# A change to a kernel

A Trainium2 kernel in Tile for eight cores. Each change is traced through the code before it is run; then its result is given, and at the end why.

## The inputs

From the reference program:

~~~python
D_MODEL = 1024
BATCH = 1
SEQ = 1024
DEPTH = 1
A_WIDTH = D_MODEL // 2
A_HEAD = 64
A_HEADS = A_WIDTH // A_HEAD
A_DECAY_RANK = 64
A_ICLR_RANK = 64
A_GATE_RANK = 128
GN_EPS = 64e-5
B_WIDTH = D_MODEL // 2
B_BLOCKS = 8
B_BLOCK = B_WIDTH // B_BLOCKS
CONV_WIDTH = 4
LRU_C = 8.0
IN_COLS = 3 * A_WIDTH + 2 * B_WIDTH + 2 * D_MODEL
N_GROUPS = 4
EXPERTS_PER_GROUP = 8
N_EXPERTS = N_GROUPS * EXPERTS_PER_GROUP
TOP_K = 2
D_EXPERT = 256
EPS = 1e-6
kernel_name = 'hybrid_rwkv7_rglru_hmoe_adaln'
~~~

The reference program's inputs, by name, type and shape, before any split over the cores:

~~~text
x: bfloat16 [1, 1024, 1024]
c: bfloat16 [1, 1024]
w_ada: bfloat16 [1, 1024, 6144]
b_ada: bfloat16 [1, 6144]
g_mix: bfloat16 [1, 1024]
w_in: bfloat16 [1, 1024, 4608]
mu_rkv: bfloat16 [1, 1536]
mu_wag: bfloat16 [1, 3, 1024]
w0: bfloat16 [1, 512]
w1: bfloat16 [1, 1024, 64]
w2: bfloat16 [1, 64, 512]
a0: bfloat16 [1, 512]
a1: bfloat16 [1, 1024, 64]
a2: bfloat16 [1, 64, 512]
g1: bfloat16 [1, 1024, 128]
g2: bfloat16 [1, 128, 512]
k_k: bfloat16 [1, 512]
k_a: bfloat16 [1, 512]
r_k: bfloat16 [1, 8, 64]
lnx_g: bfloat16 [1, 512]
lnx_b: bfloat16 [1, 512]
conv_w: bfloat16 [1, 4, 1, 512]
conv_b: bfloat16 [1, 512]
w_rgate: bfloat16 [1, 8, 64, 64]
b_rgate: bfloat16 [1, 512]
w_igate: bfloat16 [1, 8, 64, 64]
b_igate: bfloat16 [1, 512]
lam: bfloat16 [1, 512]
p_a: bfloat16 [1, 512, 1024]
p_b: bfloat16 [1, 512, 1024]
w_out: bfloat16 [1, 1024, 1024]
g_ffn: bfloat16 [1, 1024]
w_rg: bfloat16 [1, 1024, 4]
b_rg: bfloat16 [1, 4]
w_re: bfloat16 [1, 1024, 32]
b_re: bfloat16 [1, 32]
w1e: bfloat16 [1, 32, 1024, 256]
w3e: bfloat16 [1, 32, 1024, 256]
w2e: bfloat16 [1, 32, 256, 1024]
g_final: bfloat16 [1024]
w_ada_f: bfloat16 [1024, 2048]
b_ada_f: bfloat16 [2048]
~~~

## The kernel

This version passes the check below. Parts that the changes do not touch are left out, as marked.

~~~python
import math
from concourse import mybir
import concourse.bass as bass
from concourse.kernels.custom_comms.mesh import tile_mesh_alltoall_device, tile_mesh_allgather_device
A = mybir.AluOpType
F = mybir.ActivationFunctionType
BF = mybir.dt.bfloat16
F32 = mybir.dt.float32
I32 = mybir.dt.int32
U32 = mybir.dt.uint32
ALLC = ("core_a", "core_b", "hbm")
G8 = [list(range(8))]
CW = 0.5 * math.exp(-0.5)
OFFS = {'Aak': 133120,
 'Arb': 143392,
 'Ark': 178208,
 'Bt': 153632,
 'FT': 151584,
 'Gs': 126976,
 'H8': 143392,
 'Kt': 189600,
 'Lh': 49152,
 'M': 129024,
 'N': 129024,
 'No32': 131072,
 'No64': 167968,
 'Nt': 176160,
 'Pa': 172064,
 'Pb': 161824,
 'Pi': 0,
 'Pm': 137216,
 'Psi': 161824,
 'Q0': 193696,
 'Q1': 145440,
 'Q2': 176160,
 'Qt0': 172064,
 'Qt1': 182304,
 'Qt2': 129024,
 'R': 61472,
 'Ro': 6464,
 'Sc': 36864,
 'St': 145440,
 'T1': 165920,
 'T1t': 151584,
 'T2': 191648,
 'T3': 186400,
 'T4': 151584,
 'T5': 165920,
 'T5t': 182304,
 'T6t': 145440,
 'Tt2': 161824,
 'Tt3': 198816,
 'Tt4': 193696,
 'Vt': 157728,
 'W': 172064,
 'X': 147488,
 'Y': 129024,
 'Y0': 155680,
 'ar': 124928,
 'av': 135168,
 'b16': 64544,
 'b1hl': 63744,
 'b2row': 53248,
 'b32': 64800,
 'bb': 4096,
 'bias': 204416,
 'blk': 201696,
 'bon': 153632,
 'bq': 163872,
 'brf': 203808,
 'brt': 163680,
 'bt0': 38400,
 'bt1': 37376,
 'bt_': 145440,
 'btmp': 7008,
 'bu0': 37888,
 'bu1': 37120,
 'c4': 60672,
 'ca': 16672,
 'chl': 65440,
 'csum': 52384,
 'cur': 77856,
 'cv': 204096,
 'cwa': 59392,
 'cws': 85504,
 'cwt': 60416,
 'cwv': 60800,
 'cx': 15392,
 'dg': 73728,
 'eg': 49312,
 'eid': 49280,
 'eidi': 85632,
 'eps': 204256,
 'ev': 16384,
 'fo': 32768,
 'fs': 95360,
 'fsq': 34816,
 'g1row': 100352,
 'g2row': 79872,
 'g2s': 65056,
 'gat': 170016,
 'gb': 159776,
 'gbs': 49568,
 'gc': 49632,
 'ge': 49472,
 'gf': 49600,
 'gi': 49152,
 'gl': 135168,
 'h2b': 55296,
 'h2t': 49152,
 'hb': 176160,
 'heT0': 84992,
 'heT1': 54272,
 'hhl': 120832,
 'hin': 151584,
 'ho': 0,
 'id2': 202720,
 'idb': 202464,
 'idf': 195744,
 'idx': 85568,
 'io128': 202976,
 'io20': 204288,
 'j128': 203680,
 'jofs': 204384,
 'k2': 196256,
 'kf': 2048,
 'kkn': 73728,
 'kt_': 141344,
 'la': 63520,
 'lane': 52416,
 'lg': 4128,
 'lm': 60544,
 'lnb': 129024,
 'lnk': 38912,
 'lp': 14368,
 'lt': 49152,
 'lv': 126976,
 'lw': 12320,
 'lwA': 104448,
 'lwM': 36864,
 'm01': 135168,
 'm018': 203968,
 'm1g': 38656,
 'm1s': 32768,
 'm1t': 32800,
 'm2g': 203488,
 'm2s': 64,
 'm2t': 0,
 'm4': 60544,
 'mNb': 147488,
 'mT32': 148000,
 'mT64': 148256,
 'mTR': 163168,
 'mTb': 147744,
 'mg': 124928,
 'mhalf': 63712,
 'mhl': 90112,
 'minc': 162336,
 'mix': 90112,
 'mk': 61472,
 'mlow': 38144,
 'mod1': 63648,
 'mod2': 186912,
 'mt': 186400,
 'mup': 37632,
 'nid': 161824,
 'oh': 49344,
 'onesb': 201440,
 'onesf': 198304,
 'pab': 49152,
 'rbias': 95392,
 'rcv': 49152,
 'rkk': 182304,
 'rs0': 63840,
 'rstd': 63872,
 'rt': 60928,
 'rv': 51200,
 's1': 63808,
 's2row': 57344,
 'sc_': 60416,
 'sdat': 51904,
 'sfrow': 81920,
 'sge': 49152,
 'sh01': 129024,
 'sh10': 102400,
 'shrow': 75776,
 'si': 49280,
 'slot': 49344,
 'sq2': 69632,
 'sqd': 86112,
 'sqk': 36864,
 'sqs': 137216,
 'ss': 63776,
 'ssum': 49472,
 'sv': 2048,
 't8': 60992,
 'ta': 45056,
 'tg': 104448,
 'th0': 83968,
 'th1': 53248,
 'th_c': 16640,
 'ti': 155680,
 'ti_': 51904,
 'tile_f': 52352,
 'tl': 15456,
 'tmq0': 12320,
 'tmq1': 73728,
 'tmq2': 36864,
 'toh': 52096,
 'tots': 57344,
 'tr': 6144,
 'ustr': 202208,
 'v1a': 36864,
 'v1b': 201184,
 'v1t': 200864,
 'v1u': 165920,
 'v2': 63520,
 'v2d': 6208,
 'vals': 52288,
 'vc': 16384,
 'vct': 16704,
 'vid': 204192,
 'w13': 16384,
 'w2a': 0,
 'w2s': 141312,
 'wa1': 28672,
 'wa2': 16384,
 'wgc0': 28672,
 'wgc1': 96256,
 'wgc2': 65536,
 'wgc3': 112640,
 'whi': 124928,
 'win': 90208,
 'wl': 120832,
 'wlo': 130048,
 'wout': 73728,
 'wrf': 188448,
 'wrg': 65184,
 'wrs': 94208,
 'wrt': 162592,
 'x1T': 112640,
 'x1t': 65536,
 'xT': 45056,
 'x_sb': 0,
 'xc': 12320,
 'xc2': 43008,
 'xch': 40960,
 'xg0': 139296,
 'xg1': 180256,
 'xg2': 174112,
 'xg3': 141344,
 'xg4': 133120,
 'xgT0': 73728,
 'xgT1': 49152,
 'xo': 4128,
 'xown': 184352,
 'ya': 135168,
 'yb': 131072,
 'yc': 124928,
 'yrv': 96256,
 'ysd': 165920,
 'ysq': 100352,
 'yt0': 77824,
 'yt1': 51200,
 'zer': 139296}
def input_shard_spec():
    c1 = (None, ALLC)
    return {
        "w0": c1, "a0": c1, "k_k": c1, "k_a": c1, "r_k": (None, ALLC, None), "lnx_g": c1, "lnx_b": c1,
        "conv_w": (None, None, None, ALLC), "conv_b": c1, "b_rgate": c1, "b_igate": c1, "lam": c1,
        "w2": (None, None, ALLC), "a2": (None, None, ALLC), "g2": (None, None, ALLC),
        "w_rgate": (None, ALLC, None, None), "w_igate": (None, ALLC, None, None),
    }
def kernel(tc, ins, outs):
    nc = tc.nc
    V, S, PE, PL, SY = nc.vector, nc.scalar, nc.tensor, nc.gpsimd, nc.sync
    pid = nc.partition_id()
    ins = {k: v[:] for k, v in ins.items()}
    outs = [o[:] for o in outs]
    with tc.sbuf_pool(name="sb", bufs=1) as sb, tc.psum_pool(name="ps", bufs=8) as pp:
        def T(name, shape, dt=F32):
            return sb.tile(shape, dt, name=name, tag=name, offset=OFFS[name])
        ps_n = [0]
        def PS(dt=F32):
            ps_n[0] += 1
            return pp.tile([128, 512 if dt == F32 else 1024], dt, name="ps%d" % ps_n[0], tag="ps")
        H = [slice(0, 64), slice(64, 128)]
        mm = PE.matmul
        with tc.manual_schedule():
            row = lambda ap: ap.flatten().rearrange("(r c) -> r c", c=128)
            off = {}
            def vec_tile(name, src, eng):
                o = 0
                t = T(name, [sum(k for _, k in src), 128], BF)
                for n, k in src:
                    off[n] = (name, o)
                    eng.dma_start(out=t[o:o + k, :], in_=row(ins[n]))
                    o += k
                return t
# ... lines 300 to 304 left out
            def xload(i):
                SY.dma_start(out=x_sb[:, 2 * i:2 * i + 2, :], in_=ins["x"][0, i * 256:(i + 1) * 256, :].rearrange("(a p) d -> p a d", p=128))
            xload(0)
            v1a = vec_tile("v1a", [("g_mix", 8), ("b_ada", 48), ("mu_wag", 24)], SY)
            xload(1)
            m1s = T("m1s", [128, 2])
            wv = ins["w_in"][0].rearrange("(k p) c -> p k c", p=128)
            win = T("win", [128, 8, 5, 64], BF)
            wl = T("wl", [128, 8, 256], BF)
            def late_loads():
                gate = nc.dram_tensor("gate_m1", [128, 2], F32)
                SY.dma_start(out=gate[:], in_=m1s[:])
                for q in (0, 1):
                    SY.dma_start(out=win[:, :, q, :], in_=wv[:, :, bass.ds(pid * 64 + 512 * q, 64)])
                xload(2)
                xload(3)
                for n, lo, hi in (("w1", 0, 64), ("a1", 64, 128), ("g1", 128, 256)):
                    SY.dma_start(out=wl[:, :, lo:hi], in_=ins[n][0].rearrange("(k p) c -> p k c", p=128))
                for q in (3, 2, 4):
                    SY.dma_start(out=win[:, :, q, :], in_=wv[:, :, bass.ds(pid * 64 + 512 * q, 64)])
# ... lines 325 to 350 left out
            VCA = lambda n, lo, hi: (v1t if off[n][0] == "v1a" else v1u)[:, off[n][1] + lo:off[n][1] + hi]
            VC = lambda n, j=0: VCA(n, 8 * j, 8 * j + 8)
# ... lines 353 to 360 left out
            def xtrans(i):
                pt = PS(BF)
                for k in range(8):
                    PE.transpose(pt[:, k * 128:(k + 1) * 128], x_sb[:, i, k * 128:(k + 1) * 128], idb[:])
                V.tensor_copy(xT[:, :, 1 + i * 128:1 + (i + 1) * 128], pt[:].rearrange("p (k c) -> p k c", k=8))
# ... lines 366 to 368 left out
            def xsq(i, eng):
                if eng is S:
                    S.activation(sqs[:], x_sb[:, i, :], F.Square, accum_out=ss[:, i:i + 1])
                else:
                    V.scalar_tensor_tensor(sqd[:], x_sb[:, i, :], 1.0, x_sb[:, i, :], A.mult, A.mult, accum_out=ss[:, i:i + 1])
# ... lines 374 to 410 left out
            v1b = vec_tile("v1b", [("g_ffn", 8), ("g_final", 8), ("b_ada_f", 16)], SY)
# ... lines 412 to 472 left out
            def wscale(k, lo, hi):
                wk = win[:, k, lo:hi, :].rearrange("p q c -> p (q c)")
                S.activation(whi[:, k, lo * 64:hi * 64], wk, F.Copy, scale=s1[:, k:k + 1])
                V.scalar_tensor_tensor(wlo[:, k, lo * 64:hi * 64], wk, s1[:, k:k + 1], whi[:, k, lo * 64:hi * 64], A.mult, A.subtract)
# ... lines 477 to 481 left out
            gb = T("gb", [128, 512])
            def project(q):
                pq = PS()
                n = 0
                for k in range(8):
                    for w in (whi, wlo):
                        for h in range(2):
                            mm(pq[H[h], :], w[:, k, q * 64:(q + 1) * 64], xT[:, k, 1 + h * 512:1 + (h + 1) * 512], start=n == 0, stop=n == 15)
                        n += 1
                return pq
            def evict(q, pq):
                V.tensor_tensor(cur[:, q, 4:516], pq[:], R[:], A.mult)
                S.activation(cur[:, q, 4:516], cur[:, q, 4:516], F.Identity, bias=bias[:, q:q + 1])
                V.tensor_copy(cur[64:128, q, 0:4], cur[0:64, q, 512:516])
# ... lines 496 to 502 left out
            def lwm(j, lo, hi):
                PL.tensor_tensor(lwM[:, :, lo:hi], wl[:, :, lo:hi], VC("mu_wag", j).unsqueeze(2).to_broadcast([128, 8, hi - lo]), A.mult)
# ... lines 505 to 544 left out
            V.tensor_copy(bt[:], pb[:, 0:10])
            bias = T("bias", [128, 5])
            bv = bt[:].rearrange("p (a b) -> p a b", b=2)
            V.tensor_tensor(bias[:], bv[:, :, 0], bv[:, :, 1], A.add)
            v2d = T("v2d", [18, 128], BF)
            V.tensor_copy(v2d[:, 0:64], v2[:])
            V.tensor_copy(v2d[:, 64:128], v2[:])
            pv2 = PS(BF)
            PE.transpose(pv2[:, 0:18], v2d[:], idb[0:18, 0:18])
            cv = T("cv", [128, 18])
            V.tensor_copy(cv[:], pv2[:, 0:18])
            CV = lambda n, j=0: cv[:, c2[n] + j:c2[n] + j + 1]
            cx = T("cx", [128, 16])
            V.tensor_scalar(cx[:, 0:3], cv[:, c2["mu"]:c2["mu"] + 3], -1.0, 1.0, A.mult, A.add)
            V.tensor_scalar(cx[:, 3:5], cv[:, c2["w0"]:c2["w0"] + 2], 0.5, None, A.mult)
            V.tensor_scalar(cx[:, 5:6], CV("k_a"), 0.5, None, A.mult)
            V.tensor_scalar(cx[:, 6:7], CV("k_a"), -0.5, 1.0, A.mult, A.add)
            V.tensor_scalar(cx[:, 7:9], cv[:, c2["b_rgate"]:c2["b_rgate"] + 2], 0.5, None, A.mult)
            tl = T("tl", [128, 4])
            V.tensor_scalar(tl[:, 3:4], CV("lam"), -1.0, 0.0, A.mult, A.max)
            R = T("R", [128, 512])
            V.tensor_copy(R[:], pR[:])
            pL = PS()
            for g in range(2):
                for k in range(8):
                    mm(pL[:, g * 128:(g + 1) * 128], lwM[:, k, g * 128:(g + 1) * 128], ho[:, k, 0:128], start=k == 0, stop=False)
                for k in range(8):
                    mm(pL[:, g * 128:(g + 1) * 128], lwA[:, k, g * 128:(g + 1) * 128], ho[:, k, 1:129], start=False, stop=k == 7)
            pq3 = project(3)
            mix = T("mix", [128, 3, 512])
            rr_, kk_, vv_ = mix[:, 0, :], mix[:, 1, :], mix[:, 2, :]
            def mixq(q):
                tmq = T("tmq%d" % q, [128, 512])
                S.activation(tmq[:], cur[:, q, 4:516], F.Copy, scale=cx[:, q:q + 1])
                V.scalar_tensor_tensor(mix[:, q, :], cur[:, q, 3:515], CV("mu", q), tmq[:], A.mult, A.add)
            evict(1, pq1)
            evict(0, pq0)
            mixq(1)
            mixq(0)
            la = T("la", [128, 2, 128])
            S.activation(la[0:64, 0, :], pL[0:64, 0:128], F.Tanh)
            V.tensor_copy(la[64:128, 0, :], pL[64:128, 0:128])
            S.activation(la[:, 1, :], pL[:, 128:256], F.Tanh, scale=0.5)
            V.tensor_scalar(la[:, 1, :], la[:, 1, :], 0.5, 0.5, A.mult, A.add)
            lp = T("lp", [128, 2, 2, 128], BF)
            V.tensor_copy(lp[:, 0], la[:])
            V.tensor_tensor(lp[:, 1], la[:], lp[:, 0], A.subtract)
            lg = T("lg", [128, 8, 512], BF)
            tile_mesh_allgather_device(tc, lg[:], lp[:].rearrange("p a b c -> p (a b c)"), "R P F -> S P R F", replica_groups=G8)
            lgv = lg[:].rearrange("p r (a b c) -> p r a b c", a=2, b=2)
            sqk = T("sqk", [128, 512])
            S.activation(sqk[:], kk_, F.Square, scale=CV("k_k"))
            S.activation(tl[:, 0:1], CV("lam"), F.Abs)
            S.preload_act_table_set("natural_log_exp_and_others")
            S.activation(tl[:, 1:2], tl[:, 0:1], F.Exp, scale=-1.0)
            S.activation(tl[:, 2:3], tl[:, 1:2], F.Ln, bias=1.0)
            V.tensor_tensor(cx[:, 9:10], tl[:, 2:3], tl[:, 3:4], A.add)
            V.tensor_scalar(cx[:, 9:10], cx[:, 9:10], 4.0, None, A.mult)
            pkk = PS()
            mm(pkk[:], blk[:], sqk[:], start=True, stop=True)
            lnk = T("lnk", [128, 512])
            S.activation(lnk[:], pkk[:], F.Ln, bias=eps[:, 0:1])
            S.activation(lnk[:], lnk[:], F.Exp, scale=-0.5)
            S.preload_act_table_set("exp_and_others")
            kkn = T("kkn", [128, 512])
            V.scalar_tensor_tensor(kkn[:], kk_, CV("k_k"), lnk[:], A.mult, A.mult)
            pq2 = project(2)
            pq4 = project(4)
            evict(3, pq3)
            xc = T("xc", [128, 512])
            xc2 = T("xc2", [128, 512])
            V.tensor_scalar(xc[:], cur[:, 3, 4:516], CV("conv", 3), CV("conv_b"), A.mult, A.add)
            V.scalar_tensor_tensor(xc2[:], cur[:, 3, 3:515], CV("conv", 2), xc[:], A.mult, A.add)
            V.scalar_tensor_tensor(xc[:], cur[:, 3, 2:514], CV("conv", 1), xc2[:], A.mult, A.add)
            V.scalar_tensor_tensor(xc2[:], cur[:, 3, 1:513], CV("conv", 0), xc[:], A.mult, A.add)
            xch = T("xch", [128, 2, 512], BF)
            S.copy(xch[:, 0, :], xc2[:])
            V.tensor_tensor(xch[:, 1, :], xc2[:], xch[:, 0, :], A.subtract)
            evict(2, pq2)
            mixq(2)
            V.tensor_tensor(gb[:], pq4[:], R[:], A.mult)
            hhl = T("hhl", [128, 2, 8, 128], BF)
            V.tensor_copy(hhl[:, 0], ho[:, :, 1:129])
            V.tensor_tensor(hhl[:, 1], ho[:, :, 1:129], hhl[:, 0], A.subtract)
            tg = T("tg", [128, 16, 128])
            def gate_units():
                for b in range(4):
                    pgt = PS()
                    for j in range(4):
                        n = 0
                        for k in range(8):
                            for l in range(2):
                                mm(pgt[:, j * 128:(j + 1) * 128], wgc[b][:, k, j * 128:(j + 1) * 128], hhl[:, l, k, :], start=n == 0, stop=n == 15)
                                n += 1
                                if n % 8 == 0:
                                    gdone[b] = (pgt, b * 8 + j * 2 + n // 8)
                                    yield
            gdone = {}
            gu = gate_units()
            def fill(n):
                for _ in range(n):
                    next(gu, None)
            def gate_tanh(b):
                S.activation(tg[:, b * 4:b * 4 + 4, :].rearrange("p a t -> p (a t)"), gdone[b][0][:], F.Tanh, scale=0.5)
            pz, pa, pgg = PS(), PS(), PS()
            for h in range(2):
                for l in range(2):
                    rr = slice(h * 4, h * 4 + 4)
                    mm(pz[H[h], :], w2s[0:64, :], lgv[0:64, rr, l, 0, :], start=l == 0, stop=l == 1)
            for h in range(2):
                for l in range(2):
                    rr = slice(h * 4, h * 4 + 4)
                    mm(pa[H[h], :], w2s[64:128, :], lgv[64:128, rr, l, 0, :], start=l == 0, stop=l == 1)
                    mm(pgg[H[h], :], g2s[:], lgv[:, rr, l, 1, :], start=l == 0, stop=l == 1)
            pg = [PS(), PS()]
            for j in range(2):
                for h in range(2):
                    for l in range(2):
                        mm(pg[j][H[h], :], wrg[H[h], j, :], xch[H[h], l, :], start=l == 0, stop=l == 1)
            pm2 = PS()
            for i in range(6):
                for k in range(8):
                    mm(pm2[:, 2 * i:2 * i + 2], wa2[:, k, i * 128:(i + 1) * 128], chl[:, k, :], start=k == 0, stop=k == 7)
            lw = T("lw", [128, 8, 64])
            fl = lambda t: t[:].rearrange("p c t -> p (c t)")
            S.activation(fl(lw), pz[:], F.Tanh, scale=0.5, bias=cx[:, 3:4])
            ta = T("ta", [128, 512])
            S.activation(ta[:], pa[:], F.Tanh, scale=0.5, bias=cx[:, 4:5])
            V.tensor_scalar(lw[:], lw[:], 1.0, None, A.add)
            Sc = T("Sc", [128, 8, 64])
            V.tensor_tensor_scan(fl(Sc), m01[:].rearrange("p c t -> p (c t)"), fl(lw), 0.0, A.mult, A.add)
            Pm = T("Pm", [128, 8, 65])
            V.memset(Pm[:, :, 0:1], 1.0)
            Pi = T("Pi", [128, 8, 64])
            S.activation(Pi[:], Sc[:], F.Exp, scale=CW)
            S.activation(Pm[:, :, 1:65], Sc[:], F.Exp, scale=-CW)
            c8 = lambda ap: ap.rearrange("p (c t) -> p c t", c=8)
            kf = T("kf", [128, 512])
            PL.tensor_scalar(kf[:], ta[:], cx[:, 5:6], cx[:, 6:7], A.mult, A.add)
            k2 = T("k2", [128, 512])
            PL.tensor_tensor(k2[:], kk_, kf[:], A.mult)
            bb = T("bb", [128, 512])
            V.scalar_tensor_tensor(bb[:], ta[:], 1.0, kkn[:], A.add, A.mult)
            bt_ = T("bt_", [128, 8, 64])
            V.scalar_tensor_tensor(bt_[:], c8(bb[:]), 0.5, Pi[:], A.mult, A.mult)
            ar = T("ar", [128, 8, 2, 64])
            V.tensor_tensor(ar[:, :, 0, :], c8(kkn[:]), Pm[:, :, 0:64], A.mult)
            V.tensor_tensor(ar[:, :, 1, :], c8(rr_), Pm[:, :, 1:65], A.mult)
            kt_ = T("kt_", [128, 8, 64])
            V.tensor_tensor(kt_[:], c8(k2[:]), Pi[:], A.mult)
            gat = T("gat", [128, 512])
            S.copy(gat[:], pgg[:])
            tr = T("tr", [128, 512])
            ti = T("ti", [128, 512])
            S.activation(tr[:], pg[0][:], F.Tanh, scale=0.5, bias=cx[:, 7:8])
            S.activation(ti[:], pg[1][:], F.Tanh, scale=0.5, bias=cx[:, 8:9])
            sv = T("sv", [128, 512])
            V.tensor_scalar(sv[:], tr[:], cx[:, 9:10], cx[:, 9:10], A.mult, A.add)
            V.scalar_tensor_tensor(ti[:], ti[:], 1.0, xc2[:], A.add, A.mult)
            tsv = tr
            S.activation(tsv[:], sv[:], F.Tanh)
            av = T("av", [128, 512])
            S.activation(av[:], sv[:], F.Exp, scale=-1.0)
            bq = T("bq", [128, 512])
            V.tensor_tensor(bq[:], av[:], av[:], A.mult)
            V.scalar_tensor_tensor(bq[:], bq[:], 1.0, tsv[:], A.add, A.mult)
            m2t = T("m2t", [128, 12])
            V.tensor_copy(m2t[:], pm2[:, 0:12])
            m2v = m2t[:].rearrange("p (a b) -> p a b", b=2)
            m2s = T("m2s", [128, 6])
            V.tensor_tensor(m2s[:], m2v[:, :, 0], m2v[:, :, 1], A.add)
            m2g = T("m2g", [128, 8, 6])
            tile_mesh_allgather_device(tc, m2g[:], m2s[:], "R P F -> S P R F", replica_groups=G8)
            fill(12)
            pab = T("pab", [128, 8, 1024], BF)
            SY.dma_start(out=pab[0:64, :, :], in_=ins["p_a"][0].rearrange("(r c) d -> c r d", c=64))
            SY.dma_start(out=pab[64:128, :, :], in_=ins["p_b"][0].rearrange("(r c) d -> c r d", c=64))
            wout = T("wout", [128, 8, 1024], BF)
            SY.dma_start(out=wout[:], in_=ins["w_out"][0].rearrange("(k p) c -> p k c", p=128))
            wrt = T("wrt", [128, 8, 36], BF)
            SY.dma_start(out=wrt[:, :, 0:4], in_=ins["w_rg"][0].rearrange("(k p) c -> p k c", p=128))
            SY.dma_start(out=wrt[:, :, 4:36], in_=ins["w_re"][0].rearrange("(k p) c -> p k c", p=128))
            brt = T("brt", [1, 36], BF)
            SY.dma_start(out=brt[:, 0:4], in_=ins["b_rg"])
            SY.dma_start(out=brt[:, 4:36], in_=ins["b_re"])
            hall = nc.dram_tensor("hall", [1024, 1024], BF)
            ybuf = nc.dram_tensor("ybuf", [1024, 1024], BF)
            zer = T("zer", [128, 1024], BF)
            w13 = T("w13", [128, 4, 8, 512], BF)
            w2a = T("w2a", [128, 4, 2, 1024], BF)
            for j in range(4):
                SY.dma_start(out=w13[:, j, :, 0:256], in_=ins["w1e"][0][bass.ds(pid + 8 * j, 1)].rearrange("o (k p) f -> p (o k) f", p=128))
                SY.dma_start(out=w13[:, j, :, 256:512], in_=ins["w3e"][0][bass.ds(pid + 8 * j, 1)].rearrange("o (k p) f -> p (o k) f", p=128))
                SY.dma_start(out=w2a[:, j], in_=ins["w2e"][0][bass.ds(pid + 8 * j, 1)].rearrange("o (k p) f -> p (o k) f", p=128))
            xown = T("xown", [128, 1024], BF)
            SY.dma_start(out=xown[:], in_=ins["x"][0, bass.ds(pid * 128, 128), :])
            def prod(width, lhs, rhs):
                nb = (8 * width) // 512
                ts = [PS() for _ in range(nb)]
                per = 512 // width
                for c in range(8):
                    for h in range(2):
                        mm(ts[c // per][H[h], (c % per) * width:(c % per + 1) * width], lhs(c, h), rhs(c, h), start=True, stop=True)
                return ts
            bt_l = lambda c, h: bt_[H[h], c, :]
            kt_l = lambda c, h: kt_[H[h], c, :]
            ar_l = lambda c, h: ar[H[h], c, :, :].rearrange("p a t -> p (a t)")
            a_l = lambda c, h: ar[H[h], c, 0, :]
            idh = lambda c, h: idf[H[h], H[h]]
            nidh = lambda c, h: nid[H[h], H[h]]
            m8 = lambda m: m[:].unsqueeze(1).to_broadcast([128, 8, 64])
            p8 = lambda p: p[:].rearrange("p (c t) -> p c t", c=8)
            sq = lambda t: (lambda c, h: t[H[h], c, :])
            pN = prod(64, a_l, bt_l)[0]
            N = T("N", [128, 8, 64])
            V.tensor_tensor(N[:], p8(pN), m8(mNb), A.mult)
            pTR = prod(128, bt_l, ar_l)
            Nt = T("Nt", [128, 8, 64])
            No32 = T("No32", [128, 8, 64])
            No64 = T("No64", [128, 8, 64])
            Arb = T("Arb", [128, 8, 64])
            Aak = T("Aak", [128, 8, 64])
            Ark = T("Ark", [128, 8, 64])
            m4 = lambda m: m[:].unsqueeze(1).to_broadcast([128, 4, 64])
            for b in range(2):
                p4 = pTR[b][:].rearrange("p (c a t) -> p c a t", c=4, a=2)
                V.tensor_tensor(Nt[:, b * 4:b * 4 + 4, :], p4[:, :, 0, :], m4(mTb), A.mult)
                V.tensor_tensor(No32[:, b * 4:b * 4 + 4, :], p4[:, :, 0, :], m4(mT32), A.mult)
                V.tensor_tensor(No64[:, b * 4:b * 4 + 4, :], p4[:, :, 0, :], m4(mT64), A.mult)
                V.tensor_tensor(Arb[:, b * 4:b * 4 + 4, :], p4[:, :, 1, :], m4(minc), A.mult)
            T1 = T("T1", [128, 8, 64])
            T1t = T("T1t", [128, 8, 64])
            V.tensor_tensor(T1[:], N[:], m8(id2), A.add)
# ... lines 778 to 780 left out
            for b in range(2):
                p4 = pKR[b][:].rearrange("p (c a t) -> p c a t", c=4, a=2)
                V.tensor_tensor(Aak[:, b * 4:b * 4 + 4, :], p4[:, :, 0, :], mneg.unsqueeze(1).to_broadcast([128, 4, 64]), A.mult)
                V.tensor_tensor(Ark[:, b * 4:b * 4 + 4, :], p4[:, :, 1, :], m4(minc), A.mult)
            Vt = T("Vt", [128, 8, 64])
            Bt = T("Bt", [128, 8, 64])
            Kt = T("Kt", [128, 8, 64])
            X = T("X", [128, 8, 128])
            v8 = vv_.rearrange("p (c t) -> p c t", c=8)
            S.copy(Vt[:], p8(prod(64, lambda c, h: v8[H[h], c, :], idh)[0]))
            S.copy(Bt[:], p8(prod(64, bt_l, idh)[0]))
            S.copy(Kt[:], p8(prod(64, kt_l, idh)[0]))
            S.copy(X[:, :, 0:64], p8(prod(64, a_l, nidh)[0]))
            S.copy(X[:, :, 64:128], p8(prod(64, sq(Aak), sq(Vt))[0]))
            wrf = T("wrf", [128, 8, 36])
            PL.tensor_copy(wrf[:], wrt[:])
            brf = T("brf", [1, 36])
            PL.tensor_copy(brf[:], brt[:])
            PL.memset(zer[:], 0.0)
            SY.dma_start(out=ybuf[:].rearrange("(r p) d -> p r d", p=128), in_=zer[:].unsqueeze(1).to_broadcast([128, 8, 1024]))
            onesb = T("onesb", [128, 128], BF)
            PL.memset(onesb[:], 1.0)
            ustr = T("ustr", [128, 128], BF)
            PL.affine_select(ustr[:], onesb[:], [[1, 128]], A.is_gt, 0.0, base=0, channel_multiplier=-1)
            io128 = T("io128", [128, 128])
            PL.iota(io128[:], [[1, 128]], base=0, channel_multiplier=0, allow_small_or_imprecise_dtypes=True)
            io20 = T("io20", [128, 20])
            PL.iota(io20[:], [[1, 20]], base=0, channel_multiplier=0, allow_small_or_imprecise_dtypes=True)
            vid = T("vid", [128, 8, 2])
            PL.iota(vid[:, :, 0], [[0, 8]], base=0, channel_multiplier=1, allow_small_or_imprecise_dtypes=True)
            PL.iota(vid[:, :, 1], [[128, 8]], base=-4096, channel_multiplier=0, allow_small_or_imprecise_dtypes=True)
            j128 = T("j128", [128, 4, 8])
            PL.iota(j128[:], [[128, 4], [0, 8]], base=1, channel_multiplier=0, allow_small_or_imprecise_dtypes=True)
            jofs = T("jofs", [128, 4])
            PL.iota(jofs[:], [[128, 4]], base=-384, channel_multiplier=0, allow_small_or_imprecise_dtypes=True)
            m018 = T("m018", [128, 4, 8])
            PL.memset(m018[:], 1.0)
            PL.memset(m018[:, :, 0:1], 0.0)
            NX = 5
            xgs = [T("xg%d" % i, [128, 1024], BF) for i in range(NX)]
            for t in xgs:
                PL.memset(t[:], 0.0)
            def tt(name):
                return T(name, [128, 8, 64])
            Q, Qt, Tc, Tt = N, Nt, T1, T1t
            for j in range(4):
                if j < 3:
                    Q2, Q2t = tt("Q%d" % j), tt("Qt%d" % j)
                    S.copy(Q2[:], p8(prod(64, sq(Qt), sq(Q))[0]))
                    S.copy(Q2t[:], p8(prod(64, sq(Q), sq(Qt))[0]))
                if j:
                    Tn, Ttn = tt("T%d" % (j + 1)), tt("Tt%d" % (j + 1))
                    V.tensor_tensor(Tn[:], p8(prod(64, sq(Qt), sq(Tc))[0]), Tc[:], A.add)
                    V.tensor_tensor(Ttn[:], p8(prod(64, sq(Q), sq(Tt))[0]), Tt[:], A.add)
                    Tc, Tt = Tn, Ttn
                Q, Qt = Q2, Q2t
            Pa = tt("Pa")
            S.copy(Pa[:], p8(prod(64, sq(No32), sq(Tc))[0]))
            T5, T5t = tt("T5"), tt("T5t")
            V.tensor_tensor(T5[:], p8(prod(64, sq(Tt), sq(Pa))[0]), Tc[:], A.add)
            V.tensor_tensor(T5t[:], p8(prod(64, sq(Pa), sq(Tt))[0]), Tt[:], A.add)
            Pb = tt("Pb")
            S.copy(Pb[:], p8(prod(64, sq(No64), sq(T5))[0]))
            T6t = tt("T6t")
            V.tensor_tensor(T6t[:], p8(prod(64, sq(Pb), sq(T5t))[0]), T5t[:], A.add)
            lnb = T("lnb", [128, 512])
            S.preload_act_table_set("natural_log_exp_and_others")
            S.activation(lnb[:], bq[:], F.Ln, bias=eps[:, 1:2])
            S.activation(lnb[:], lnb[:], F.Exp, scale=0.5)
            V.scalar_tensor_tensor(ti[:], ti[:], 0.5, lnb[:], A.mult, A.mult)
            hb = T("hb", [128, 512])
            V.tensor_tensor_scan(hb[0:64, :], av[0:64, :], ti[0:64, :], 0.0, A.mult, A.add)
            hin = T("hin", [128, 1])
            V.tensor_copy(hin[64:128, :], hb[0:64, 511:512])
            V.tensor_tensor_scan(hb[64:128, :], av[64:128, :], ti[64:128, :], hin[64:128, :], A.mult, A.add)
            pvb = PS(BF)
            PE.transpose(pvb[:, 0:32], v1b[:], idb[0:32, 0:32])
            v1u = T("v1u", [128, 32])
            V.tensor_copy(v1u[:], pvb[:, 0:32])
            mod2 = T("mod2", [128, 48])
            V.tensor_tensor(mod2[:, 0:32].rearrange("p (r f) -> p r f", f=4), m2g[:, :, 0:4], VCA("b_ada", 16, 48).rearrange("p (r f) -> p r f", f=4), A.add)
            V.tensor_tensor(mod2[:, 32:48].rearrange("p (r f) -> p r f", f=2), m2g[:, :, 4:6], VCA("b_ada_f", 0, 16).rearrange("p (r f) -> p r f", f=2), A.add)
            V.tensor_scalar(mod2[:, 0:8], mod2[:, 0:8], 0.5, None, A.mult)
            V.scalar_tensor_tensor(mod2[:, 16:24], mod2[:, 16:24], 1.0, VC("g_ffn"), A.add, A.mult)
            V.scalar_tensor_tensor(mod2[:, 40:48], mod2[:, 40:48], 1.0, VC("g_final"), A.add, A.mult)
            pmt = PS()
            PE.transpose(pmt[0:48, 0:128], mod2[:], idf[:])
            mt = T("mt", [48, 2, 128], BF)
            V.tensor_copy(mt[:, 0, :], pmt[0:48, 0:128])
            V.tensor_tensor(mt[:, 1, :], pmt[0:48, 0:128], mt[:, 0, :], A.subtract)
            def bcast(name, j0, dt):
                t = T(name, [128, 1024], dt)
                for b in range(2):
                    px = PS()
                    for j in range(4):
                        sel = idb[0:48, j0 + b * 4 + j:j0 + b * 4 + j + 1].to_broadcast([48, 128])
                        mm(px[:, j * 128:(j + 1) * 128], sel, mt[:, 0, :], start=True, stop=dt == BF)
                        if dt == F32:
                            mm(px[:, j * 128:(j + 1) * 128], sel, mt[:, 1, :], start=False, stop=True)
                    S.copy(t[:, b * 512:(b + 1) * 512], px[:])
                return t
            M = T("M", [128, 8, 128])
            pM = prod(128, sq(T6t), sq(X))
            for b in range(2):
                (S.copy if b else V.tensor_copy)(M[:, b * 4:b * 4 + 4, :], pM[b][:].rearrange("p (c t) -> p c t", c=4))
            m1_l = lambda c, h: M[H[h], c, 0:64]
            m2_l = lambda c, h: M[H[h], c, 64:128]
            FT = tt("FT")
            V.tensor_tensor(FT[:], p8(prod(64, m1_l, sq(Bt))[0]), m8(id2), A.add)
            def prod2(l1, r1, l2, r2):
                p = PS()
                for c in range(8):
                    for h in range(2):
                        o = p[H[h], c * 64:(c + 1) * 64]
                        mm(o, l1(c, h), r1(c, h), start=True, stop=False)
                        mm(o, l2(c, h), r2(c, h), start=False, stop=True)
                return p
            Psi = T("Psi", [128, 8, 128])
            PL.memset(Psi[:], 0.0)
            V.tensor_tensor(Psi[:, :, 64:128], p8(prod2(sq(Bt), m2_l, sq(Kt), sq(Vt))), Pm[:, :, 64:65].to_broadcast([128, 8, 64]), A.mult)
            rkk = T("rkk", [128, 512])
            V.scalar_tensor_tensor(rkk[:], rr_, CV("r_k"), k2[:], A.mult, A.mult)
            W = tt("W")
            V.tensor_tensor(W[:], p8(prod(64, m1_l, sq(Arb))[0]), ar[:, :, 1, :], A.add)
            Y0 = T("Y0", [128, 512])
            S.copy(Y0[:], prod2(m2_l, sq(Arb), sq(Vt), sq(Ark))[:])
            ysd = T("ysd", [128, 8, 2, 128], BF)
            def ysplit(src, dp, h, lo_eng):
                d = ysd[H[dp], h * 4:h * 4 + 4, :, :]
                s4 = src[H[h], :].rearrange("p (r t) -> p r t", r=4)
                S.copy(d[:, :, 0, :], s4)
                if h == dp:
                    V.tensor_tensor(d[:, :, 1, :], s4, d[:, :, 0, :], A.subtract)
                else:
                    f = T("sh%d%d" % (dp, h), [128, 512])
                    S.copy(f[H[dp], :], src[H[h], :])
                    V.tensor_tensor(d[:, :, 1, :], f[H[dp], :].rearrange("p (r t) -> p r t", r=4), d[:, :, 0, :], A.subtract)
            gl = T("gl", [128, 512])
            S.activation(gl[:], gb[:], F.Gelu_apprx_tanh, bias=bias[:, 4:5])
            gate_tanh(0)
            S.preload_act_table_set("natural_log_exp_and_others")
            St = T("St", [128, 9, 128])
            V.memset(St[:, 0, :], 0.0)
            V.tensor_copy(St[:, 0, 0:64], id2[:])
            pG = PS()
            pY = PS()
            bon = T("bon", [128, 512])
            for c in range(8):
                pc = PS()
                for h in range(2):
                    mm(pc[H[h], 0:128], FT[H[h], c, :], St[H[h], c, :], start=True, stop=True)
                V.scalar_tensor_tensor(St[:, c + 1, :], pc[:, 0:128], Pm[:, c, 64:65], Psi[:, c, :], A.mult, A.add)
                mm(pG[64:128, c * 64:(c + 1) * 64], St[64:128, c, 0:64], W[64:128, c, :], start=True, stop=True)
                for h in range(2):
                    mm(pY[H[h], c * 64:(c + 1) * 64], St[H[h], c, 64:128], W[H[h], c, :], start=c == 0, stop=True, skip_group_check=True)
                if c == 1:
                    pbn = PS()
                    mm(pbn[:], blk[:], rkk[:], start=True, stop=True)
                elif c < 7:
                    fill(1)
                if c == 3:
                    V.tensor_tensor(bon[:], pbn[:], vv_, A.mult)
            Gs = T("Gs", [128, 512])
            V.tensor_copy(Gs[64:128, :], pG[64:128, :])
# ... lines 945 to 948 left out
            Y = T("Y", [128, 512])
# ... lines 950 to 1141 left out
            def egather(i):
                PL.indirect_dma_start(xgs[i % NX][:], None, hall[:], bass.IndirectOffsetOnAxis(ap=idx[:, i:i + 1], axis=0), bounds_check=1023, oob_is_err=False)
            ew = {}
            def estage_t(i):
                sfx = "%d" % (i % 2)
                xg = xgs[i % NX]
                pt = PS(BF)
                for k in range(8):
                    PE.transpose(pt[:, k * 128:(k + 1) * 128], xg[:, k * 128:(k + 1) * 128], idb[:])
                xgT = T("xgT" + sfx, [128, 1024], BF)
                V.tensor_copy(xgT[:, 0:512], pt[:, 0:512])
                S.copy(xgT[:, 512:1024], pt[:, 512:1024])
                e = slice(i, i + 1) if i < 4 else bass.ds(PE.value_load(eidi[0:1, i - 4:i - 3], min_val=0, max_val=3), 1)
                ew[i] = (xgT, e)
# ... lines 1156 to 1168 left out
            def estage_y(i):
                heT, e = ew[i]
                yt = T("yt%d" % (i % 2), [128, 1024], BF)
                for n in range(2):
                    po = PS()
                    for f in range(2):
                        mm(po[:], heT[:, f * 128:(f + 1) * 128], w2a[:, e, f, n * 512:(n + 1) * 512].rearrange("p o c -> p (o c)"), start=f == 0, stop=f == 1)
                    if n:
                        S.activation(yt[:, 512:1024], po[:], F.Copy, scale=cws[:, i:i + 1])
                    else:
                        V.tensor_scalar(yt[:, 0:512], po[:], cws[:, i:i + 1], None, A.mult)
                PL.indirect_dma_start(ybuf[:], bass.IndirectOffsetOnAxis(ap=idx[:, i:i + 1], axis=0), yt[:], None, bounds_check=1023, oob_is_err=False)
# ... lines 1181 to 1217 left out
~~~

## The check

Each version is built for the chip and then run in the instruction-level simulator with its race detector on. The run must end, and the outputs must be finite and agree with the reference within bounds. A version can fail by a data race, a semaphore race, a deadlock, NaN or inf, wrong values, a read of memory that it has not written, or a refusal by the build. The simulator fills memory that was never written with NaN and refuses most reads of bytes that still belong to an earlier tile. Tile gives a tile its slot at its first write; tiles of one tag take their slots in the order in which the code first writes them, while other ready work may be reordered; a deadlock over slots is found when the kernel is built.

## Change 1, to the kernel above

~~~diff
--- before.py
+++ after.py
@@ -11,258 +11,258 @@
 ALLC = ("core_a", "core_b", "hbm")
 G8 = [list(range(8))]
 CW = 0.5 * math.exp(-0.5)
-OFFS = {'Aak': 133120,
- 'Arb': 143392,
- 'Ark': 178208,
- 'Bt': 153632,
- 'FT': 151584,
- 'Gs': 126976,
- 'H8': 143392,
- 'Kt': 189600,
+OFFS = {'Aak': 141312,
+ 'Arb': 153632,
+ 'Ark': 188448,
+ 'Bt': 163872,
+ 'FT': 161824,
+ 'Gs': 129024,
+ 'H8': 143360,
+ 'Kt': 199840,
  'Lh': 49152,
  'M': 129024,
  'N': 129024,
  'No32': 131072,
- 'No64': 167968,
- 'Nt': 176160,
- 'Pa': 172064,
- 'Pb': 161824,
- 'Pi': 0,
- 'Pm': 137216,
- 'Psi': 161824,
- 'Q0': 193696,
- 'Q1': 145440,
- 'Q2': 176160,
- 'Qt0': 172064,
- 'Qt1': 182304,
+ 'No64': 178208,
+ 'Nt': 186400,
+ 'Pa': 182304,
+ 'Pb': 172064,
+ 'Pi': 12288,
+ 'Pm': 149504,
+ 'Psi': 172064,
+ 'Q0': 203936,
+ 'Q1': 155680,
+ 'Q2': 186400,
+ 'Qt0': 182304,
+ 'Qt1': 192544,
  'Qt2': 129024,
- 'R': 61472,
- 'Ro': 6464,
- 'Sc': 36864,
- 'St': 145440,
- 'T1': 165920,
- 'T1t': 151584,
- 'T2': 191648,
- 'T3': 186400,
- 'T4': 151584,
- 'T5': 165920,
- 'T5t': 182304,
- 'T6t': 145440,
- 'Tt2': 161824,
- 'Tt3': 198816,
- 'Tt4': 193696,
- 'Vt': 157728,
- 'W': 172064,
- 'X': 147488,
- 'Y': 129024,
- 'Y0': 155680,
- 'ar': 124928,
- 'av': 135168,
- 'b16': 64544,
- 'b1hl': 63744,
+ 'R': 53280,
+ 'Ro': 2336,
+ 'Sc': 32768,
+ 'St': 155680,
+ 'T1': 176160,
+ 'T1t': 161824,
+ 'T2': 201888,
+ 'T3': 196640,
+ 'T4': 161824,
+ 'T5': 176160,
+ 'T5t': 192544,
+ 'T6t': 155680,
+ 'Tt2': 172064,
+ 'Tt3': 207008,
+ 'Tt4': 203936,
+ 'Vt': 167968,
+ 'W': 182304,
+ 'X': 157728,
+ 'Y': 131072,
+ 'Y0': 165920,
+ 'ar': 143360,
+ 'av': 133120,
+ 'b16': 63552,
+ 'b1hl': 64832,
  'b2row': 53248,
- 'b32': 64800,
- 'bb': 4096,
- 'bias': 204416,
- 'blk': 201696,
- 'bon': 153632,
- 'bq': 163872,
- 'brf': 203808,
- 'brt': 163680,
- 'bt0': 38400,
- 'bt1': 37376,
- 'bt_': 145440,
- 'btmp': 7008,
- 'bu0': 37888,
- 'bu1': 37120,
+ 'b32': 63808,
+ 'bb': 0,
+ 'bias': 212608,
+ 'blk': 209888,
+ 'bon': 163872,
+ 'bq': 174112,
+ 'brf': 212000,
+ 'brt': 173920,
+ 'bt0': 29952,
+ 'bt1': 28928,
+ 'bt_': 155680,
+ 'btmp': 2880,
+ 'bu0': 29440,
+ 'bu1': 28672,
  'c4': 60672,
  'ca': 16672,
- 'chl': 65440,
+ 'chl': 64704,
  'csum': 52384,
- 'cur': 77856,
- 'cv': 204096,
+ 'cur': 90112,
+ 'cv': 212288,
  'cwa': 59392,
- 'cws': 85504,
+ 'cws': 89600,
  'cwt': 60416,
  'cwv': 60800,
- 'cx': 15392,
- 'dg': 73728,
+ 'cx': 57376,
+ 'dg': 53280,
  'eg': 49312,
  'eid': 49280,
- 'eidi': 85632,
- 'eps': 204256,
+ 'eidi': 89728,
+ 'eps': 212448,
  'ev': 16384,
  'fo': 32768,
- 'fs': 95360,
+ 'fs': 111744,
  'fsq': 34816,
- 'g1row': 100352,
- 'g2row': 79872,
- 'g2s': 65056,
- 'gat': 170016,
- 'gb': 159776,
+ 'g1row': 143360,
+ 'g2row': 83968,
+ 'g2s': 64064,
+ 'gat': 180256,
+ 'gb': 170016,
  'gbs': 49568,
  'gc': 49632,
  'ge': 49472,
  'gf': 49600,
  'gi': 49152,
- 'gl': 135168,
+ 'gl': 133120,
  'h2b': 55296,
  'h2t': 49152,
- 'hb': 176160,
- 'heT0': 84992,
+ 'hb': 186400,
+ 'heT0': 89088,
  'heT1': 54272,
- 'hhl': 120832,
- 'hin': 151584,
- 'ho': 0,
- 'id2': 202720,
- 'idb': 202464,
- 'idf': 195744,
- 'idx': 85568,
- 'io128': 202976,
- 'io20': 204288,
- 'j128': 203680,
- 'jofs': 204384,
- 'k2': 196256,
- 'kf': 2048,
- 'kkn': 73728,
- 'kt_': 141344,
- 'la': 63520,
+ 'hhl': 137216,
+ 'hin': 161824,
+ 'ho': 8192,
+ 'id2': 210912,
+ 'idb': 210656,
+ 'idf': 205984,
+ 'idx': 89664,
+ 'io128': 211168,
+ 'io20': 212480,
+ 'j128': 211872,
+ 'jofs': 212576,
+ 'k2': 135168,
+ 'kf': 10240,
+ 'kkn': 14336,
+ 'kt_': 147456,
+ 'la': 14368,
  'lane': 52416,
- 'lg': 4128,
+ 'lg': 0,
  'lm': 60544,
  'lnb': 129024,
- 'lnk': 38912,
- 'lp': 14368,
+ 'lnk': 34816,
+ 'lp': 30720,
  'lt': 49152,
- 'lv': 126976,
- 'lw': 12320,
- 'lwA': 104448,
- 'lwM': 36864,
- 'm01': 135168,
- 'm018': 203968,
- 'm1g': 38656,
- 'm1s': 32768,
- 'm1t': 32800,
- 'm2g': 203488,
- 'm2s': 64,
- 'm2t': 0,
+ 'lv': 129024,
+ 'lw': 28672,
+ 'lwA': 81920,
+ 'lwM': 28672,
+ 'm01': 146432,
+ 'm018': 212160,
+ 'm1g': 33024,
+ 'm1s': 33088,
+ 'm1t': 33120,
+ 'm2g': 211680,
+ 'm2s': 2112,
+ 'm2t': 2048,
  'm4': 60544,
- 'mNb': 147488,
- 'mT32': 148000,
- 'mT64': 148256,
- 'mTR': 163168,
- 'mTb': 147744,
- 'mg': 124928,
- 'mhalf': 63712,
- 'mhl': 90112,
- 'minc': 162336,
- 'mix': 90112,
- 'mk': 61472,
- 'mlow': 38144,
- 'mod1': 63648,
- 'mod2': 186912,
- 'mt': 186400,
- 'mup': 37632,
- 'nid': 161824,
+ 'mNb': 157728,
+ 'mT32': 158240,
+ 'mT64': 158496,
+ 'mTR': 173408,
+ 'mTb': 157984,
+ 'mg': 129024,
+ 'mhalf': 64800,
+ 'mhl': 77824,
+ 'minc': 172576,
+ 'mix': 106496,
+ 'mk': 61504,
+ 'mlow': 29696,
+ 'mod1': 64736,
+ 'mod2': 197152,
+ 'mt': 196640,
+ 'mup': 29184,
+ 'nid': 172064,
  'oh': 49344,
- 'onesb': 201440,
- 'onesf': 198304,
+ 'onesb': 209632,
+ 'onesf': 206496,
  'pab': 49152,
- 'rbias': 95392,
+ 'rbias': 111776,
  'rcv': 49152,
- 'rkk': 182304,
- 'rs0': 63840,
- 'rstd': 63872,
+ 'rkk': 192544,
+ 'rs0': 64928,
+ 'rstd': 64960,
  'rt': 60928,
  'rv': 51200,
- 's1': 63808,
+ 's1': 64896,
  's2row': 57344,
  'sc_': 60416,
  'sdat': 51904,
- 'sfrow': 81920,
+ 'sfrow': 86016,
  'sge': 49152,
- 'sh01': 129024,
- 'sh10': 102400,
- 'shrow': 75776,
+ 'sh01': 131072,
+ 'sh10': 143360,
+ 'shrow': 79872,
  'si': 49280,
  'slot': 49344,
  'sq2': 69632,
- 'sqd': 86112,
- 'sqk': 36864,
- 'sqs': 137216,
- 'ss': 63776,
+ 'sqd': 57408,
+ 'sqk': 28672,
+ 'sqs': 107584,
+ 'ss': 64864,
  'ssum': 49472,
- 'sv': 2048,
+ 'sv': 0,
  't8': 60992,
- 'ta': 45056,
- 'tg': 104448,
- 'th0': 83968,
+ 'ta': 8192,
+ 'tg': 81920,
+ 'th0': 88064,
  'th1': 53248,
  'th_c': 16640,
- 'ti': 155680,
+ 'ti': 165920,
  'ti_': 51904,
  'tile_f': 52352,
- 'tl': 15456,
+ 'tl': 57440,
  'tmq0': 12320,
- 'tmq1': 73728,
- 'tmq2': 36864,
+ 'tmq1': 55328,
+ 'tmq2': 2048,
  'toh': 52096,
  'tots': 57344,
- 'tr': 6144,
- 'ustr': 202208,
- 'v1a': 36864,
- 'v1b': 201184,
- 'v1t': 200864,
- 'v1u': 165920,
- 'v2': 63520,
- 'v2d': 6208,
+ 'tr': 4096,
+ 'ustr': 210400,
+ 'v1a': 32768,
+ 'v1b': 209376,
+ 'v1t': 209056,
+ 'v1u': 176160,
+ 'v2': 64576,
+ 'v2d': 2080,
  'vals': 52288,
  'vc': 16384,
  'vct': 16704,
- 'vid': 204192,
+ 'vid': 212384,
  'w13': 16384,
  'w2a': 0,
- 'w2s': 141312,
+ 'w2s': 64448,
  'wa1': 28672,
  'wa2': 16384,
- 'wgc0': 28672,
- 'wgc1': 96256,
+ 'wgc0': 73728,
+ 'wgc1': 112640,
  'wgc2': 65536,
- 'wgc3': 112640,
- 'whi': 124928,
- 'win': 90208,
- 'wl': 120832,
- 'wlo': 130048,
- 'wout': 73728,
- 'wrf': 188448,
- 'wrg': 65184,
- 'wrs': 94208,
- 'wrt': 162592,
- 'x1T': 112640,
+ 'wgc3': 120832,
+ 'whi': 129024,
+ 'win': 98368,
+ 'wl': 103488,
+ 'wlo': 141312,
+ 'wout': 90112,
+ 'wrf': 198688,
+ 'wrg': 64192,
+ 'wrs': 110592,
+ 'wrt': 172832,
+ 'x1T': 106496,
  'x1t': 65536,
- 'xT': 45056,
+ 'xT': 36864,
  'x_sb': 0,
- 'xc': 12320,
- 'xc2': 43008,
- 'xch': 40960,
- 'xg0': 139296,
- 'xg1': 180256,
- 'xg2': 174112,
- 'xg3': 141344,
- 'xg4': 133120,
- 'xgT0': 73728,
+ 'xc': 32768,
+ 'xc2': 30720,
+ 'xch': 10240,
+ 'xg0': 147456,
+ 'xg1': 190496,
+ 'xg2': 184352,
+ 'xg3': 151584,
+ 'xg4': 141312,
+ 'xgT0': 77824,
  'xgT1': 49152,
- 'xo': 4128,
- 'xown': 184352,
- 'ya': 135168,
- 'yb': 131072,
- 'yc': 124928,
- 'yrv': 96256,
- 'ysd': 165920,
- 'ysq': 100352,
- 'yt0': 77824,
+ 'xo': 0,
+ 'xown': 194592,
+ 'ya': 133120,
+ 'yb': 135168,
+ 'yc': 77824,
+ 'yrv': 73728,
+ 'ysd': 176160,
+ 'ysq': 79872,
+ 'yt0': 81920,
  'yt1': 51200,
- 'zer': 139296}
+ 'zer': 151584}
 def input_shard_spec():
     c1 = (None, ALLC)
     return {
@@ -600,6 +600,9 @@
             S.activation(tl[:, 2:3], tl[:, 1:2], F.Ln, bias=1.0)
             V.tensor_tensor(cx[:, 9:10], tl[:, 2:3], tl[:, 3:4], A.add)
             V.tensor_scalar(cx[:, 9:10], cx[:, 9:10], 4.0, None, A.mult)
+            hhl = T("hhl", [128, 2, 8, 128], BF)
+            V.tensor_copy(hhl[:, 0], ho[:, :, 1:129])
+            V.tensor_tensor(hhl[:, 1], ho[:, :, 1:129], hhl[:, 0], A.subtract)
             pkk = PS()
             mm(pkk[:], blk[:], sqk[:], start=True, stop=True)
             lnk = T("lnk", [128, 512])
@@ -609,7 +612,6 @@
             kkn = T("kkn", [128, 512])
             V.scalar_tensor_tensor(kkn[:], kk_, CV("k_k"), lnk[:], A.mult, A.mult)
             pq2 = project(2)
-            pq4 = project(4)
             evict(3, pq3)
             xc = T("xc", [128, 512])
             xc2 = T("xc2", [128, 512])
@@ -620,12 +622,6 @@
             xch = T("xch", [128, 2, 512], BF)
             S.copy(xch[:, 0, :], xc2[:])
             V.tensor_tensor(xch[:, 1, :], xc2[:], xch[:, 0, :], A.subtract)
-            evict(2, pq2)
-            mixq(2)
-            V.tensor_tensor(gb[:], pq4[:], R[:], A.mult)
-            hhl = T("hhl", [128, 2, 8, 128], BF)
-            V.tensor_copy(hhl[:, 0], ho[:, :, 1:129])
-            V.tensor_tensor(hhl[:, 1], ho[:, :, 1:129], hhl[:, 0], A.subtract)
             tg = T("tg", [128, 16, 128])
             def gate_units():
                 for b in range(4):
@@ -656,6 +652,7 @@
                     rr = slice(h * 4, h * 4 + 4)
                     mm(pa[H[h], :], w2s[64:128, :], lgv[64:128, rr, l, 0, :], start=l == 0, stop=l == 1)
                     mm(pgg[H[h], :], g2s[:], lgv[:, rr, l, 1, :], start=l == 0, stop=l == 1)
+            pq4 = project(4)
             pg = [PS(), PS()]
             for j in range(2):
                 for h in range(2):
@@ -692,6 +689,9 @@
             V.tensor_tensor(ar[:, :, 1, :], c8(rr_), Pm[:, :, 1:65], A.mult)
             kt_ = T("kt_", [128, 8, 64])
             V.tensor_tensor(kt_[:], c8(k2[:]), Pi[:], A.mult)
+            evict(2, pq2)
+            mixq(2)
+            V.tensor_tensor(gb[:], pq4[:], R[:], A.mult)
             gat = T("gat", [128, 512])
             S.copy(gat[:], pgg[:])
             tr = T("tr", [128, 512])
@@ -715,7 +715,7 @@
             V.tensor_tensor(m2s[:], m2v[:, :, 0], m2v[:, :, 1], A.add)
             m2g = T("m2g", [128, 8, 6])
             tile_mesh_allgather_device(tc, m2g[:], m2s[:], "R P F -> S P R F", replica_groups=G8)
-            fill(12)
+            fill(4)
             pab = T("pab", [128, 8, 1024], BF)
             SY.dma_start(out=pab[0:64, :, :], in_=ins["p_a"][0].rearrange("(r c) d -> c r d", c=64))
             SY.dma_start(out=pab[64:128, :, :], in_=ins["p_b"][0].rearrange("(r c) d -> c r d", c=64))
~~~

### Trace

1. The diff, hunk by hunk.
 (a) `OFFS`: most SBUF byte offsets are new; tags and shapes stay.
 (b) `hhl` and its two vector writes move from after `xch` to before `pkk`. It reads `ho`.
 (c) `pq4 = project(4)` leaves its place after `pq2` and lands after the `pa`/`pgg` matmuls. It touches tag "ps", `whi`, `wlo`, `xT`.
 (d) `evict(2, pq2)`, `mixq(2)` and the `gb` product move to after `kt_`. They touch `cur`, `tmq2`, `mix`, `R`, `gb`.
 (e) `fill(12)` becomes `fill(4)`: it advances the generator `gate_units`, which writes the `pgt` PSUM tiles.

2. Places where the new addresses meet the moved code. Does the early `hhl` cover live bytes? `hhl` is 2*8*128*2 = 4096 B at 137216..141312. `whi` starts at 129024; at 8*320*2 = 5120 B it ends at 134144. `wlo` starts at 141312. `k2` is 135168..137216. No overlap with these. `ho` is read by `pL` and `hhl` only in the printed part; with rows of at least 129 floats it covers 8192..12320. `xch` (10240..12288) and `ta` (8192..10240) now lie in it, and both are written after `hhl` has read `ho`. The move of `hhl` serves that reuse.

3. `lg` is 8*512*2 = 8192 B at 0..8192. On it lie `bb` (0..2048), `tmq2` (2048..4096), `tr` (4096..6144), `sv` (0) and `m2t` (2048). Is `lg` still read when `tmq2` is written? Its readers are the `pz`, `pa` and `pgg` matmuls, issued before the moved `mixq(2)`; Tile orders the later tile after the release of the earlier one. `bb` is read by `bt_` before `sv`, and `tmq2` by `mix` before `m2t`. These close.

4. Later `project(4)`: who overwrites its inputs first? `xT` (36864 to 53264, if 1025 columns) is covered by `w13` and `pab`, loaded after `fill(4)`. `wlo` (141312..146432) is covered by `ar` (143360..147456), written after `project(4)` in the code. `whi` is covered by `av` (133120), also later. `R` (53280..55328) is read by `evict(2)` and `gb` before the `pab` load at 49152..65536. `cx` (57376..57440) is last read by `sv`, again before `pab`. `cur` at 90112 is last read by `mixq(2)`, before `wout` (90112..106496). `kkn` (14336..16384) follows `la` (14368..15392), which `lp` has already consumed. Each reuse comes after the last printed read.

5. Does the top of the map still fit? The highest tile is `jofs`, 212576 + 16 = 212592 B. The Trainium skill's SBUF page gives about 208 KiB usable per partition; about 400 B remain. `io20` is 212480..212560. It fits.

6. PSUM slots, 8 of tag "ps". `pq2` is now held until after `kt_`. First writes in order: `pq2`, `pz`, `pa`, `pgg`, `pq4`, `pg[0]`, `pg[1]`, `pm2`. That is 8 live at most, if everything older has been freed: `pkk` by `lnk`, `pq3` by `evict(3)`, `pL` by `la`, `pq0`/`pq1` by their evictions. Those releases all stand earlier in the code. The ninth, the first `pgt`, waits for one of the eight; `pz` is freed by the first `lw` activation, which needs no `pgt`. No cycle.

7. Does `mix[:, 2]` still arrive before its readers? `vv_` is read by `v8` in the `Vt` product and by `bon`; both are after the moved `mixq(2)`. `gb` is read by `gl`, much later. Nothing between reads them. Closed.

8. Now `fill`. The generator's counts: per `b`, 4 values of `j`, each with n from 1 to 16, and `if n % 8 == 0:` yields at n = 8 and n = 16. That is 2 yields per `j`, 8 per `b`, 32 in all.
 - Unit 1: b = 0, j = 0, k = 0..3; `gdone[0] = (pgt, 1)`.
 - Unit 2: j = 0 ends with stop at n == 15; columns 0..127 complete.
 - Units 3 and 4: j = 1; columns 128..255 complete.
 - Units 5..8: j = 2 and 3, columns 256..511. Unit 9 begins b = 1.
 
 After the former `fill(12)`: 8 units for b = 0 and 4 for b = 1, so `pgt` of b = 0 was whole. After `fill(4)`: columns 0..255 only.

9. Who reads it first? `gate_tanh(0)`, just after `gl`: `S.activation(tg[:, b * 4:b * 4 + 4, :]..., gdone[b][0][:], F.Tanh, scale=0.5)`. The source is the whole tile, 128 x 512. `gdone[0]` exists since unit 1, so Python raises no KeyError and the partial tile is taken silently.

10. Does any other call advance the generator between `fill(4)` and `gate_tanh(0)`? Printed calls of `fill` in that range: none. The `fill(1)` calls stand in the loop `for c in range(8)`, which follows `gate_tanh(0)`; c = 0, 2, 3, 4, 5, 6 give six units, too late. Lines 778 to 780 are left out. Three names used around them have no other printed definition or write: `pKR`, `mneg`, and the contents of `T1t` (allocated in print, read as `Tt`). Three lines for three needs leave no room for a `fill` line, and the same lines gave the earlier version nothing it required.

11. Could the missing columns have been written by something else? `pgt = PS()` is a fresh tile, and the only matmuls into it are those of `gate_units`. Units 5 and 6, which start column 256, are issued by the loop at c = 0 and c = 2, after the activation in code order. Tile's dependency tracking would then order those writes behind the read, not before it. So on every schedule the activation reads columns 256..511 of a bank that this tile has not written. The eight banks have all held earlier tiles (step 6), so the bytes still belong to an earlier tile, which the simulator refuses; on a never-used bank they would be NaN.

12. Remaining places, briefly. The loop then issues units 5 to 10; `tg` is at 81920..90112, first written by `gate_tanh(0)`, after `lwA` (81920..90112) has been read by `pL`. How the left-out lines 945 onward complete blocks 1 to 3 is unseen, but it comes later and cannot repair the earlier read.

13. Ranking. The relocation and the reordering of `hhl`, `pq4`, `evict(2)` and `gb` show no fault in the printed lines. The cut to `fill(4)` leaves 4 of the 8 units that `gate_tanh(0)` needs, on every schedule, so columns 256..511 are read unwritten. Wrong values or NaN in `tg` would be the consequence if the read were allowed; the refused read is met first. The forecast is a failure by a read of memory that still holds another tile's data.

Verdict before the run: it reads memory that it has not written, or goes out of bounds (chance of passing: 4 in 100).

### Result

The version read memory that it had not written, or went out of bounds.

~~~text
concourse.bass_interp.WorkerFailure: Worker process crashed during simulation: 1 (exit code 1), 2 (exit code 1), 3 (exit code 1), 4 (exit code 1), 5 (exit code 1), 6 (exit code 1), 7 (exit code 1), 8 (exit code 1)
Worker 1 raised RuntimeError: Attempt to read data for psum tensor ps29_956 (id: 29) accessed memory that's potentially conflicting with
- ps22_791 (line 286, id: 22)
(The other workers' errors are in this exception's `raised`, and on stderr.)
~~~

## Trying a fix

Steps 8 to 11 found it. `ps29_956` is likely block 0's `pgt`, read by `gate_tanh(0)` after four of eight units. Counted back through the eight tiles before it, `ps22_791` is `pz`, whose slot step 6 hands to it. Eight units go before that read, restoring twelve.

~~~diff
--- before.py
+++ after.py
@@ -918,4 +918,5 @@
             gl = T("gl", [128, 512])
             S.activation(gl[:], gb[:], F.Gelu_apprx_tanh, bias=bias[:, 4:5])
+            fill(8)
             gate_tanh(0)
             S.preload_act_table_set("natural_log_exp_and_others")
~~~

Units 5 to 8 write columns 256..511 before the read; units 9 to 12 restore the former count, so the loop and the unseen lines meet the generator where they did before. No printed tile written in between covers `hhl` at 137216..141312, `wgc0` or `wgc1`. Block 1's tile takes a slot whose readers all stand earlier, so no cycle appears. The main risk is a fault of the new map in left-out code, hidden by the first crash. Chance of passing: 85 in 100.

The patched version passed the check.

The passing run confirms that the eight added units cure the refused read. The patched version was not run on a chip. Units 5 to 8 alone complete block 0; likely only left-out lines could need units 9 to 12. The patch keeps `fill(4)` at its place and puts the other eight units right before the read. By the printed code, the missing units could stand anywhere between `fill(4)` and the read.

## Why change 1 failed

`gate_tanh(0)` reads all 512 columns of block 0's `pgt`, but `fill(4)` has issued only the matmuls for columns 0..255. The units for columns 256..511 come after the read in code order, so Tile orders them behind it. The unwritten columns still belong to the slot's earlier tile, and the message reports that refused read. Before the change, `fill(12)` issued all eight units of block 0 first.

A chip would be harmed (not run): nothing resets PSUM data, per the Trainium skill's PSUM page, so half of `tg[:, 0:4]` would be tanh of leftovers.

The trace in hindsight. Steps 8 to 11 decided it, and their counts hold.

Step 5 is false: "The highest tile is `jofs`, 212576 + 16 = 212592 B". `bias` sits at 212608 with 5 floats, ending at 212628; about 200 B remain under about 212,800, not 400. It still fits.

Step 10 leaned on left-out lines 778 to 780, arguing "Three lines for three needs leave no room for a `fill` line"; that was a guess. The failing run shows that those lines do not supply all four missing units. Step 11's choice of a refused read over NaN is also settled: the message names a conflicting earlier tile. The trace named no second fault, and the patched version showed none.

To carry over. When a change cuts or moves the calls that advance a generator which writes a tile piecewise, count the yields needed to write the columns that each read covers and compare them with those issued before that read. A handle registered at the first yield does not show that the tile is complete.
